# A change to a kernel

A Trainium2 kernel in Tile. Each change is traced through the code before it is run; then its result is given, and at the end why.

## The inputs

From the reference program:

~~~python
D_MODEL = 1024
BATCH = 1
SEQ = 512
DEPTH = 1
N_MEM = 256
D_FF = 2816
D_CONV = D_MODEL
CONV_WIDTH = 31
D_SGU = D_MODEL
SGU_GROUPS = 4
CHUNK = 128
X_HEADS = 4
X_HEAD_DIM = D_MODEL // X_HEADS
D_IN = 2 * D_CONV + 2 * D_SGU + 2 * D_MODEL
EPS_RMS = 1e-6
EPS_LN = 1e-5
kernel_name = "hybrid_conformer_gmlp_memxattn_block"
_drawn_inputs = setup_inputs
def setup_inputs(seed: int = 0) -> dict:
    key = jax.random.key(seed)
    ks = jax.random.split(key, 32)
    def dense(k, shape, fan_in):
        return jax.random.normal(k, shape, jnp.float32) * (fan_in ** -0.5)
    def gain(k, shape):
        return 1.0 + 0.02 * jax.random.normal(k, shape, jnp.float32)
    def small(k, shape):
        return 0.02 * jax.random.normal(k, shape, jnp.float32)
    L = DEPTH
    return {
        "x": jax.random.normal(ks[0], (BATCH, SEQ, D_MODEL), jnp.float32),
        "mem": jax.random.normal(ks[1], (BATCH, N_MEM, D_MODEL), jnp.float32),
        "ffn1_norm": gain(ks[2], (L, D_MODEL)),
        "ffn1_w_gu": dense(ks[3], (L, D_MODEL, 2 * D_FF), D_MODEL),
        "ffn1_w_down": dense(ks[4], (L, D_FF, D_MODEL), D_FF),
        "mix_norm": gain(ks[5], (L, D_MODEL)),
        "w_in": dense(ks[6], (L, D_MODEL, D_IN), D_MODEL),
        "b_in": small(ks[7], (L, D_IN)),
        "conv_w": dense(ks[8], (L, CONV_WIDTH, D_CONV), CONV_WIDTH),
        "conv_b": small(ks[9], (L, D_CONV)),
        "conv_ln_g": gain(ks[10], (L, D_CONV)),
        "conv_ln_b": small(ks[11], (L, D_CONV)),
        "w_a_out": dense(ks[12], (L, D_CONV, D_MODEL), D_CONV),
        "sgu_ln_g": gain(ks[13], (L, D_SGU)),
        "sgu_ln_b": small(ks[14], (L, D_SGU)),
        "sgu_w": dense(ks[15], (L, SGU_GROUPS, CHUNK, CHUNK), CHUNK),
        "sgu_b": gain(ks[16], (L, SGU_GROUPS, CHUNK)),
        "w_b_out": dense(ks[17], (L, D_SGU, D_MODEL), D_SGU),
        "w_out": dense(ks[18], (L, D_MODEL, D_MODEL), D_MODEL),
        "xattn_norm": gain(ks[19], (L, D_MODEL)),
        "mem_norm": gain(ks[20], (L, D_MODEL)),
        "w_q": dense(ks[21], (L, D_MODEL, D_MODEL), D_MODEL),
        "w_kv": dense(ks[22], (L, D_MODEL, 2 * D_MODEL), D_MODEL),
        "w_o": dense(ks[23], (L, D_MODEL, D_MODEL), D_MODEL),
        "ffn2_norm": gain(ks[24], (L, D_MODEL)),
        "ffn2_w_gu": dense(ks[25], (L, D_MODEL, 2 * D_FF), D_MODEL),
        "ffn2_w_down": dense(ks[26], (L, D_FF, D_MODEL), D_FF),
        "final_norm": gain(ks[27], (D_MODEL,)),
    }
def setup_inputs(seed=0):
    import zlib
    import numpy as np
    out = dict(_drawn_inputs(seed))
    spreads = {}
    factors = {'ffn1_norm': 6.219,
     'mix_norm': 4.545,
     'b_in': 4.824,
     'conv_b': 16.87,
     'conv_ln_g': 49.438,
     'conv_ln_b': 47.773,
     'sgu_ln_g': 21.979,
     'sgu_ln_b': 22.479,
     'sgu_b': 8.0,
     'xattn_norm': 8.0,
     'mem_norm': 8.0,
     'ffn2_norm': 24.282,
     'final_norm': 30.436}
    for name, (base, spread) in spreads.items():
        noise = np.random.default_rng([zlib.crc32(name.encode()), seed]).standard_normal(out[name].shape)
        drawn = base * np.exp(spread * noise) if base else spread * noise
        out[name] = __import__('jax').numpy.asarray(drawn.astype(out[name].dtype))
    for name, factor in factors.items():
        out[name] = (out[name] * factor).astype(out[name].dtype)
    return out
~~~

## The kernel

This version passes the check below. Parts that the changes do not touch are left out, as marked.

~~~python
import math
from collections import deque
from contextlib import ExitStack
import concourse.bass as bass
import concourse.tile as tile
from concourse import mybir
from concourse.masks import make_identity
from concourse._compat import with_exitstack
F32 = mybir.dt.float32
F32R = mybir.dt.float32r
AF = mybir.ActivationFunctionType
ALU = mybir.AluOpType
PSUM = bass.MemoryType.PSUM
P = 128
D = 1024
T = 512
NM = 256
DT = D // P
TT = T // P
MT = NM // P
DFF = 2816
FT = DFF // P
CW = 31
GROUPS = 4
GD = D // GROUPS
HEADS = 4
HD = D // HEADS
EPS_RMS = 1e-6
EPS_LN = 1e-5
HT2 = T // 2
NPL = 6
NPAIR = FT - NPL
CHUNKS = ((0, 2), (2, 4), (4, 6), (6, 8), (8, 11))
MM_US, SPLIT_US, OP_US = 0.65, 1.14, 0.66
VECS = [("ffn1_norm", 8), ("mix_norm", 8), ("xattn_norm", 8), ("mem_norm", 8), ("ffn2_norm", 8),
# ... lines 36 to 41 left out
NV = _o
VW = 416
@with_exitstack
def conformer_layer(ctx: ExitStack, tc: tile.TileContext, xT, memT, vecs, rows, w_gp1, w_gs1, w_dn1, w_in_f, w_in_t,
                    w_a, w_b, sgu_wT, w_out, w_q, w_k, w_v, w_o, w_gp2, w_gs2, w_dn2, outT):
    nc = tc.nc
    V, S, G, PE = nc.vector, nc.scalar, nc.gpsimd, nc.tensor
    const = ctx.enter_context(tc.tile_pool(name="const", bufs=1))
    per = ctx.enter_context(tc.tile_pool(name="per", bufs=1))
    ps = ctx.enter_context(tc.tile_pool(name="ps", bufs=6, space=PSUM))
    ps2 = ctx.enter_context(tc.tile_pool(name="ps2", bufs=2, space=PSUM))
    vec = const.tile([P, VW], F32, name="vec")
    h = const.tile([P, DT, T], F32, name="h")
    ident = const.tile([P, P], F32, name="ident")
    ones = const.tile([P, P], F32, name="ones")
    avg = const.tile([P, P], F32, name="avg")
    mhalf = vec[:, NV:NV + TT]
    make_identity(nc, ident)
    G.memset(ones, 1.0)
    G.memset(avg, 1.0 / D)
    G.memset(mhalf, -0.5)
    per.tile([P, 24], F32, name="fill")
    pool = {}
    evs = [7]
    def stage(stack, sizes, n_ev):
        for name in sizes:
            pool[name] = stack.enter_context(tc.tile_pool(name=name, bufs=1, reuse_waits="tile"))
        evs[0] = n_ev
    def col(name, i):
        return vec[:, VOFF[name] + i:VOFF[name] + i + 1]
    def ev(name, n=T, dt=F32):
        return pool["tmp"].tile([P, n], dt, tag="ev", name=name, bufs=evs[0])
    def wfetch(srcs, name):
        raw = pool["wpool"].tile([P, 1024], F32, tag="raw", name=name, bufs=4)
        n = 0
        for src in srcs:
            m = src.shape[1] * src.shape[2]
            nc.sync.dma_start(out=raw[:, n:n + m], in_=src.rearrange("p k c -> p (k c)"))
            n += m
        return raw[:, :n]
    def wsplit(raw, c, name):
        n = raw.shape[1]
        hi = pool["wpool"].tile([P, 1024], F32R, tag="whi", name=name + "h", bufs=3)[:, :n]
        lo = pool["wpool"].tile([P, 1024], F32R, tag="wlo", name=name + "l", bufs=3)[:, :n]
        S.copy(out=hi, in_=raw)
        V.tensor_tensor(out=lo, in0=raw, in1=hi.bitcast(F32), op=ALU.subtract)
        return hi.rearrange("p (k c) -> p k c", c=c), lo.rearrange("p (k c) -> p k c", c=c)
    def wload(src, name):
        return wsplit(wfetch([src], name), src.shape[2], name)
    def mm3(out, whi, wlo, ahi, alo, start, stop):
        PE.matmul(out, whi, ahi, start=start, stop=False)
        PE.matmul(out, whi, alo, start=False, stop=False)
        PE.matmul(out, wlo, ahi, start=False, stop=stop)
    soon, later = deque(), deque()
    room = [None]
    def spend(us):
        if room[0] is not None:
            room[0] = min(room[0], 4.0) - us
            while (soon or later) and room[0] > 0:
                steps = soon or later
                used = next(steps[0], None)
                if used is None:
                    steps.popleft()
                    continue
                room[0] -= used
                if steps is later and len(steps) > 1:
                    steps[0], steps[1] = steps[1], steps[0]
    def finish(steps):
        while steps:
            for _ in steps.popleft():
                pass
    def new_ps(name):
        return ps.tile([P, T], F32, tag="mm", name=name)
    def part(acc, wsrc, ahi, alo, k0, k1, name):
        nk = wsrc.shape[1]
        whi, wlo = wload(wsrc[:, k0:k1, :], f"{name}w{k0}")
        for k in range(k0, k1):
            mm3(acc, whi[:, k - k0, :], wlo[:, k - k0, :], ahi[k], alo[k], k == 0, k == nk - 1)
        spend(SPLIT_US - MM_US * (k1 - k0) * acc.shape[1] / T)
    def linear(wsrc, ahi, alo, name, n=T):
        nk = wsrc.shape[1]
        acc = new_ps(name)[:, :n]
        for k0 in range(0, nk, 8):
            part(acc, wsrc, ahi, alo, k0, min(nk, k0 + 8), name)
        return acc
    def linear_pair(wsrcs, ahi, alo, name):
        accs = [new_ps(f"{name}{i}") for i in range(2)]
        for k0 in range(0, DT, DT // 2):
            ks = slice(k0, k0 + DT // 2)
            whi, wlo = wsplit(wfetch([w[:, ks, :] for w in wsrcs], f"{name}w{k0}"), P, f"{name}w{k0}")
            for k in range(k0, k0 + DT // 2):
                for i in range(2):
                    c = i * DT // 2 + k - k0
                    mm3(accs[i], whi[:, c, :], wlo[:, c, :], ahi[k], alo[k], k == 0, k == DT - 1)
        return accs
    def linear_rows(wsrc, ahi, alo, ntok, name):
        nk = wsrc.shape[1]
        accs = [new_ps(f"{name}{t}") for t in range(ntok)]
        for k0 in range(0, nk, 2):
            whi, wlo = wload(wsrc[:, k0:k0 + 2, :], f"{name}w{k0}")
            for k in (k0, k0 + 1):
                for t in range(ntok):
                    a_h, a_l = ahi[k][:, t * P:(t + 1) * P], alo[k][:, t * P:(t + 1) * P]
                    PE.matmul(accs[t], a_h, whi[:, k - k0, :], start=k == 0, stop=False)
                    PE.matmul(accs[t], a_h, wlo[:, k - k0, :], start=False, stop=False)
                    PE.matmul(accs[t], a_l, whi[:, k - k0, :], start=False, stop=k == nk - 1)
            spend(SPLIT_US - MM_US * 2 * ntok)
        return accs
    def split(hi, lo, src):
        S.copy(out=hi, in_=src)
        V.tensor_tensor(out=lo, in0=src, in1=hi.bitcast(F32), op=ALU.subtract)
    def split_scaled(hi, lo, src, g):
        S.activation(hi, src, AF.Copy, scale=g)
        V.scalar_tensor_tensor(out=lo, in0=src, scalar=g, in1=hi.bitcast(F32), op0=ALU.mult, op1=ALU.subtract)
    def add_square(acc, src, first):
        if first:
            S.activation(acc, src, AF.Square)
        else:
            sq = ev("sq", acc.shape[1])
            S.activation(sq, src, AF.Square)
            V.tensor_tensor(out=acc, in0=acc, in1=sq, op=ALU.add)
    def pow_mhalf(ms, n, name):
        r = per.tile([P, TT], F32, tag="rcol", name=name, bufs=3)[:, :n]
        G.tensor_tensor(out=r, in0=ms, in1=mhalf[:, :n], op=ALU.pow)
        return r
    def rstat(accs, n, eps, name, copy=True):
        nt = n // P
        pc = ps2.tile([P, T], F32, tag="st", name=name + "c")[:, :nt]
        for t in range(nt):
            for i, acc in enumerate(accs):
                PE.matmul(pc[:, t:t + 1], acc[:, t * P:(t + 1) * P], avg[:, 0:1], start=i == 0, stop=i == len(accs) - 1)
        ms = per.tile([P, TT], F32, tag="ms", name=name + "m", bufs=2)[:, :nt]
        V.tensor_scalar(out=ms, in0=pc, scalar1=eps, scalar2=None, op0=ALU.add)
        rc = pow_mhalf(ms, nt, name + "r")
        dg = ev(name + "d", n)
        for t in range(nt):
            V.tensor_scalar(out=dg[:, t * P:(t + 1) * P], in0=ident, scalar1=rc[:, t:t + 1], scalar2=None, op0=ALU.mult)
        pb = ps2.tile([P, T], F32, tag="st", name=name + "b")[:, :n]
        PE.matmul(pb, ones, dg, start=True, stop=True)
        if not copy:
            return rc, pb
        rb = per.tile([P, n], F32, tag=f"rb{n}", name=name + "rb", bufs=1)
        S.copy(out=rb, in_=pb)
        return rc, rb
    def new_acc(name):
        return per.tile([P, T], F32, tag="acc", name=name, bufs=1)
    def slot(name, dt=F32):
        return pool["big"].tile([P, T], dt, tag="s", name=name, bufs=50)
    def pair(name):
        return slot(name + "h", F32R), slot(name + "l", F32R)
    def add_half(m, pd, ts=slice(0, T)):
        V.scalar_tensor_tensor(out=h[:, m, ts], in0=pd, scalar=0.5, in1=h[:, m, ts], op0=ALU.mult, op1=ALU.add)
    FFN_POOLS = ("xops", "wp", "wt", "wr", "wtt", "fp", "tmp")
    def raw2(name):
        return pool["wr"].tile([P, 2048], F32, tag="r", name=name, bufs=2)
    def tt(name):
        return pool["wtt"].tile([P, 1024], F32R, tag="t", name=name, bufs=8)
    def pt6(name, dt=F32R):
        return pool["wp"].tile([P, 1536], dt, tag="p", name=name, bufs=4)
    def t8(name):
        return pool["wt"].tile([P, 2048], F32, tag="t", name=name, bufs=1)
    def f4(name):
        return pool["fp"].tile([P, 2, T], F32R, tag="f", name=name, bufs=6)
    def b128(t):
        return t.rearrange("p (k c) -> p k c", c=P)
    def plain_x():
        his = [f4(f"xh{i}") for i in range(4)]
        los = [pt6(f"xl{i}") for i in range(3)]
        return [his[k // 2][:, k % 2, :] for k in range(DT)], [los[k // 3][:, k % 3 * T:(k % 3 + 1) * T] for k in range(DT)]
    def plain_split(raw, name, src=None):
        hi, lo = tt(name + "h"), tt(name + "l")
        if src is None:
            split(hi, lo, raw)
        else:
            S.copy(out=hi, in_=raw)
            S.activation(lo, raw, AF.Copy, scale=-1.0)
            G.dma_start(out=lo, in_=src, accum_op=ALU.add)
        return b128(hi), b128(lo)
    def plain_mm(accs, w, xh, xl, kh, ks, gu=(0, 1)):
        whi, wlo = w
        for i in gu:
            for k in ks:
                kk = kh * 4 + k
                mm3(accs[i], whi[:, i * 4 + k, :], wlo[:, i * 4 + k, :], xh[kk], xl[kk], kk == 0, kk == DT - 1)
    def plain_up(w_gp, j, xh, xl, by_dma):
        raw = raw2(f"pw{j}")
        nc.sync.dma_start(out=raw, in_=w_gp[j])
        accs = [new_ps(f"pl{j}{i}") for i in range(2)]
        for kh in range(2):
            s = slice(kh * 1024, (kh + 1) * 1024)
            w = plain_split(raw[:, s], f"pw{j}{kh}", w_gp[j][:, s] if by_dma else None)
            plain_mm(accs, w, xh, xl, kh, range(4))
        return accs
    def plain_f(accs, rb, fd, i):
        pg, pu = accs
        g1 = ev("g1")
        u1 = ev("u1")
        if rb is not None:
            V.tensor_tensor(out=g1, in0=pg, in1=rb, op=ALU.mult)
            S.activation(g1, g1, AF.Silu)
            V.tensor_tensor(out=u1, in0=pu, in1=rb, op=ALU.mult)
            V.tensor_tensor(out=u1, in0=g1, in1=u1, op=ALU.mult)
        else:
            S.activation(g1, pg, AF.Silu)
            V.tensor_tensor(out=u1, in0=pu, in1=g1, op=ALU.mult)
        split(fd[0][:, i, :], fd[1][:, i, :], u1)
    OPS = ("a11", "a21", "a12", "a22", "m7", "m6", "m5", "m3")
    def normed(g, rb, tf, pf):
        x, src = [], []
        for i in range(4):
            if i < 2:
                la, lb = tf[:, i * 1024:i * 1024 + T], tf[:, i * 1024 + T:(i + 1) * 1024]
            elif i == 2:
                la, lb = pf[:, :T], pf[:, T:1024]
            else:
                la, lb = pf[:, 1024:], ev("lb")
            for t, k in ((la, 2 * i), (lb, 2 * i + 1)):
                V.scalar_tensor_tensor(out=t, in0=h[:, k, :], scalar=col(g, k), in1=rb, op0=ALU.mult, op1=ALU.mult)
            hi, lo = (pool["xops"].tile([P, 8 * HT2], F32R, tag="x", name=f"x{c}{i}", bufs=8) for c in "hl")
            if i < 3:
                lab = tf[:, i * 1024:(i + 1) * 1024] if i < 2 else pf[:, :1024]
                split(hi[:, :1024], lo[:, :1024], lab)
            else:
                split(hi[:, :T], lo[:, :T], la)
                split(hi[:, T:1024], lo[:, T:1024], lb)
            x.append((hi, lo))
            src.append((la, lb))
        return x, src
    def operands(x, src):
        out = []
        for (hi, lo), (la, lb) in zip(x, src):
            a11, a21, a12, a22 = la[:, :HT2], la[:, HT2:], lb[:, :HT2], lb[:, HT2:]
            ma, mb = ev("ma"), ev("mb")
            m7, m6, s1, r = ma[:, :HT2], ma[:, HT2:], mb[:, :HT2], mb[:, HT2:]
            V.tensor_tensor(out=m7, in0=a11, in1=a21, op=ALU.subtract)
            V.tensor_tensor(out=s1, in0=a21, in1=a22, op=ALU.subtract)
            V.tensor_tensor(out=m6, in0=s1, in1=a11, op=ALU.subtract)
            V.tensor_tensor(out=r, in0=a12, in1=m6, op=ALU.add)
            split(hi[:, 4 * HT2:6 * HT2], lo[:, 4 * HT2:6 * HT2], ma)
            nh, nl = hi[:, 6 * HT2:], lo[:, 6 * HT2:]
            S.activation(nh, mb, AF.Copy, scale=-1.0)
            V.scalar_tensor_tensor(out=nl, in0=mb, scalar=-1.0, in1=nh.bitcast(F32), op0=ALU.mult, op1=ALU.subtract)
            out.append({n: (hi[:, c * HT2:(c + 1) * HT2], lo[:, c * HT2:(c + 1) * HT2]) for c, n in enumerate(OPS)})
        return out
    def strassen_w(src, name):
        raw = raw2(name)
        nc.sync.dma_start(out=raw, in_=src)
        ph, pl = pt6(name + "ph"), pt6(name + "pl")
        n = 1536
        S.copy(out=ph, in_=raw[:, :n])
# ... lines 292 to 310 left out
        return out
    def prod(bank, w, x, nm, start):
        wn, xn = nm
        whi, wlo = w[wn]
        for i in range(4):
            ahi, alo = x[i][xn]
            PE.matmul(bank, whi[:, i, :], ahi, start=start and i == 0, stop=False, skip_group_check=True)
            PE.matmul(bank, whi[:, i, :], alo, start=False, stop=False, skip_group_check=True)
            PE.matmul(bank, wlo[:, i, :], ahi, start=False, stop=i == 3, skip_group_check=True)
    def strassen_double(srcs, x, name):
        bx, by, bv, bz = (new_ps(name + c) for c in "xyvz")
        a, b, v, z = (ev(name + "s" + c) for c in "abvz")
        for i, src in enumerate(srcs):
# ... lines 324 to 335 left out
        S.copy(out=z, in_=bz)
# ... lines 337 to 341 left out
    def double_f(srcs, x, fd, name):
        c11, c21, n12, n22 = strassen_double(srcs, x, name)
        for half, (u, g) in enumerate(((c11, n12), (c21, n22))):
            S.activation(g, g, AF.Silu, scale=-1.0)
            V.tensor_tensor(out=u, in0=u, in1=g, op=ALU.mult)
            s = slice(half * HT2, (half + 1) * HT2)
            u3 = u.rearrange("p (i t) -> p i t", i=2)
            split(fd[0][:, :, s], fd[1][:, :, s], u3)
    def new_f(d):
        return f4(f"fh{d}"), f4(f"fl{d}")
    def down_w(w_dn, q, c0, c1, name):
        nk = (c1 - c0) * 2
        per_block = 1024 // (nk * P)
        raw = raw2(name)[:, :2 * nk * P]
# ... lines 356 to 365 left out
    def down_mm(out, w, fds, ks, ts=slice(0, T)):
        nk = 2 * len(fds)
        for k in ks:
            fh, fl = fds[k // 2]
            mm3(out, w[0][:, k, :], w[1][:, k, :], fh[:, k % 2, ts], fl[:, k % 2, ts], k == 0, k == nk - 1)
    def down(w_dn, ci, fs, done, last=None):
        c0, c1 = CHUNKS[ci]
        fds = [fs[d] for d in range(c0, c1)]
        nk = 2 * (c1 - c0)
        for q in range(DT // 2):
            w = down_w(w_dn, q, c0, c1, f"dn{ci}{q}")
            if last is not None and q == DT // 2 - 1:
                pd = new_ps(f"d{ci}{2 * q}")
                down_mm(pd, w[0], fds, range(nk))
                add_half(2 * q, pd)
                done(2 * q)
                last(w[1], fds, nk)
                continue
            pds = [new_ps(f"d{ci}{2 * q + i}") for i in range(2)]
            for ks in (range(0, nk - 2), range(nk - 2, nk)):
                for i in range(2):
                    down_mm(pds[i], w[i], fds, ks)
            for i in range(2):
                add_half(2 * q + i, pds[i])
                done(2 * q + i)
    def ffn(firsts, g, acc, nm, w_gp, w_gs, w_dn, done, last=None):
        tf, pf = t8("xf"), pt6("xg", F32)
        _, rb = rstat([acc], T, EPS_RMS, nm)
        x, src = normed(g, rb, tf, pf)
        xh, xl = ([x[k // 2][c][:, k % 2 * T:(k % 2 + 1) * T] for k in range(DT)] for c in range(2))
        fs = {0: new_f(0)}
        for j in range(2):
            plain_f(firsts[j], rb, fs[0], j)
        for j in range(2, NPL):
            if j % 2 == 0:
                fs[j // 2] = new_f(j // 2)
            plain_f(plain_up(w_gp, j, xh, xl, True), None, fs[j // 2], j % 2)
            if j == 2:
                ops = operands(x, src)
        after = {2: 0, 4: 1, 6: 2, 8: 3}
        if NPL // 2 - 1 in after:
            down(w_dn, after[NPL // 2 - 1], fs, lambda m: None)
        for d in range(NPL // 2, FT // 2):
            fs[d] = new_f(d)
            j = 2 * d - NPL
            double_f([w_gs[j], w_gs[j + 1]], ops, fs[d], f"s{d}")
            if d in after:
                down(w_dn, after[d], fs, lambda m: None)
        down(w_dn, len(CHUNKS) - 1, fs, done, last)
    with ExitStack() as stack:
        stage(stack, FFN_POOLS, 7)
        HF = DT // 2
        xh, xl = plain_x()
        raws = [raw2(f"first{j}") for j in range(2)]
        for k in range(DT):
            nc.sync.dma_start(out=h[:, k, :], in_=xT[:, k, :])
            if k == 0:
                nc.sync.dma_start(out=vec[:, :NV], in_=vecs)
            if k % 2 == 0:
                j, kh = k // 2 % 2, k // HF
                s = slice(kh * 1024, (kh + 1) * 1024)
                nc.sync.dma_start(out=raws[j][:, s], in_=w_gp1[j][:, s])
        firsts = [[new_ps(f"f{j}{i}") for i in range(2)] for j in range(2)]
        ws = {}
        for k in range(DT):
            split_scaled(xh[k], xl[k], h[:, k, :], col("ffn1_norm", k))
            kh, kk = k // HF, k % HF
            if kk < 2:
                ws[kk] = plain_split(raws[kk][:, kh * 1024:(kh + 1) * 1024], f"fw{kk}{kh}")
            if kk == 0:
                continue
            for j in range(2):
                plain_mm(firsts[j], ws[j], xh, xl, kh, (0, 1) if kk == 1 else (kk,))
        acc = new_acc("acc0")
        for k in range(DT):
            add_square(acc, h[:, k, :], k == 0)
        accs = [acc]
        def done1(m):
            if m == 0:
                accs[0] = new_acc("acc1")
            add_square(accs[0], h[:, m, :], m == 0)
        ffn(firsts, "ffn1_norm", acc, "n1", w_gp1, w_gs1, w_dn1, done1)
        acc = accs[0]
    middle = ctx.enter_context(ExitStack())
    stage(middle, ("wpool", "xp", "big", "tmp"), 5)
    xhi = pool["xp"].tile([P, DT, T], F32R, name="xhi")
    xlo = pool["xp"].tile([P, DT, T], F32R, name="xlo")
    xh = [xhi[:, k, :] for k in range(DT)]
    xl = [xlo[:, k, :] for k in range(DT)]
    def split_x(m, g):
        split_scaled(xhi[:, m, :], xlo[:, m, :], h[:, m, :], col(g, m))
    def prep(m, g, acc):
        split_x(m, g)
        add_square(acc, h[:, m, :], m == 0)
    mh, ml = [], []
    macc = per.tile([P, NM], F32, tag="macc", name="macc", bufs=1)
    def mem_operands(k0):
        raw = wfetch([memT[:, k0:k0 + HF, :]], f"mem{k0}")
        for k in range(HF):
            if k % 2 == 0:
                hi, lo = pair(f"m{k0 + k}")
            c = slice(k % 2 * NM, (k % 2 + 1) * NM)
            m = raw[:, k * NM:(k + 1) * NM]
            split_scaled(hi[:, c], lo[:, c], m, col("mem_norm", k0 + k))
            add_square(macc, m, k0 + k == 0)
            mh.append(hi[:, c])
            ml.append(lo[:, c])
    for k0 in range(0, DT, HF):
        mem_operands(k0)
    mrc, mrb = rstat([macc], NM, EPS_RMS, "nm")
    kts = []
    def key(m):
        if m % 2 == 0:
            kts.append(slot(f"kt{m}"))
        pk = linear(w_k[m], mh, ml, f"pk{m}", n=NM)
        V.tensor_tensor(out=kts[-1][:, m % 2 * NM:(m % 2 + 1) * NM], in0=pk, in1=mrb, op=ALU.mult)
        spend(OP_US / 2)
    for m in range(6):
        key(m)
        if m == 1:
            _, rb = rstat([acc], T, EPS_RMS, "n2")
            for k in range(DT):
                t = ev("xn")
                V.scalar_tensor_tensor(out=t, in0=h[:, k, :], scalar=col("mix_norm", k), in1=rb, op0=ALU.mult,
                                       op1=ALU.mult)
                split(xh[k], xl[k], t)
    csum = slot("csum")
    aps, cv, done = [], {}, []
    def conv(i):
        c = slot(f"cv{i}")
        cv[i] = c
        for back in range(CW):
            o, w = c[:, back:], col("conv_w", i * CW + CW - 1 - back)
            if back == 0:
                S.activation(o, aps[i], AF.Identity, scale=w, bias=col("conv_b", i))
            else:
                V.scalar_tensor_tensor(out=o, in0=aps[i][:, :T - back], scalar=w, in1=o, op0=ALU.mult, op1=ALU.add)
                yield OP_US
        done.append(c)
        if len(done) > 1:
            V.tensor_tensor(out=csum, in0=done[0] if len(done) == 2 else csum, in1=c, op=ALU.add)
        yield OP_US
    room[0] = 0
    for i in range(DT):
        pv = linear(w_in_f[i], xh, xl, f"av{i}")
        pg = linear(w_in_f[DT + i], xh, xl, f"ag{i}")
        g1 = ev("ag1")
        S.activation(g1, pg, AF.Sigmoid, bias=col("b_in", 8 + i))
        ap = slot(f"ap{i}")
        V.scalar_tensor_tensor(out=ap, in0=pv, scalar=col("b_in", i), in1=g1, op0=ALU.add, op1=ALU.mult)
        aps.append(ap)
        spend(OP_US)
        later.append(conv(i))
    wsr = slot("wsr")
    nc.gpsimd.dma_start(out=wsr, in_=sgu_wT.rearrange("s g t -> s (g t)"))
    wsr3 = wsr.rearrange("s (g t) -> s g t", g=GROUPS)
    G.affine_select(out=wsr3, in_=wsr3, compare_op=ALU.is_ge, fill=0.0, base=0, pattern=[[0, GROUPS], [1, P]],
                    channel_multiplier=-1)
    wsh, wsl = pair("ws")
    split(wsh, wsl, wsr)
    def row(i, half, name):
        t = slot(name)
        nc.gpsimd.dma_start(out=t, in_=rows[i:i + 1, half * T:(half + 1) * T].partition_broadcast(P))
        return t
    def token_major(which):
        out = [[None, None] for _ in range(TT)]
        for half in range(2):
            br = row(which, half, f"br{which}{half}")
            accs = linear_rows(w_in_t[2 * which + half], xh, xl, TT, f"r{which}{half}")
            for t in range(TT):
                o = slot(f"uv{which}{half}{t}")
                V.tensor_tensor(out=o, in0=accs[t], in1=br, op=ALU.add)
                S.activation(o, o, AF.Gelu_apprx_tanh)
                out[t][half] = o
            spend(TT * OP_US)
        return out
    vb = token_major(1)
    gr = [row(2, i, f"gr{i}") for i in range(2)]
    bb = [row(3, i, f"bb{i}") for i in range(2)]
    def norm_v():
        for t in range(TT):
            st = pool["tmp"].tile([P, 2, 6], F32, tag="st6", name="st", bufs=2)
            for half in range(2):
                V.bn_stats(out=st[:, half, :], in_=vb[t][half])
                yield OP_US
            mv = pool["tmp"].tile([P, 2], F32, tag="mv", name="mv", bufs=2)
            V.bn_aggr(out=mv, in_=st)
            va = pool["tmp"].tile([P, 1], F32, tag="va", name="va", bufs=2)
            V.tensor_scalar(out=va, in0=mv[:, 1:2], scalar1=EPS_LN, scalar2=None, op0=ALU.add)
            rs = pow_mhalf(va, 1, "rs")
            for half in range(2):
                V.scalar_tensor_tensor(out=vb[t][half], in0=vb[t][half], scalar=mv[:, 0:1], in1=gr[half],
                                       op0=ALU.subtract, op1=ALU.mult)
                yield OP_US
            for half in range(2):
                V.scalar_tensor_tensor(out=vb[t][half], in0=vb[t][half], scalar=rs, in1=bb[half], op0=ALU.mult,
                                       op1=ALU.add)
                yield OP_US
    soon.append(norm_v())
    ub = token_major(0)
    def split_v(half, t):
        vh, vl = pair("v")
        split(vh, vl, vb[t][half])
        spend(OP_US)
        return vh, vl
    def mix(half, t, vh, vl):
        pm = new_ps("pm")
        for g2 in range(2):
            gs = slice(g2 * GD, (g2 + 1) * GD)
            ws = slice((2 * half + g2) * P, (2 * half + g2 + 1) * P)
            mm3(pm[:, gs], wsh[:, ws], wsl[:, ws], vh[:, gs], vl[:, gs], True, True)
        for g2 in range(2):
            gs = slice(g2 * GD, (g2 + 1) * GD)
            V.scalar_tensor_tensor(out=ub[t][half][:, gs], in0=pm[:, gs], scalar=col("sgu_b", 2 * half + g2),
                                   in1=ub[t][half][:, gs], op0=ALU.add, op1=ALU.mult)
        spend(OP_US)
    obh, obl = [], []
    def transposed_u(k):
        pt = ps2.tile([P, T], F32, tag="st", name="pt")
        for t in range(TT):
            PE.transpose(pt[:, t * P:(t + 1) * P], ub[t][k // 4][:, (k % 4) * P:(k % 4 + 1) * P], ident)
        hi, lo = pair(f"ob{k}")
        split(hi, lo, pt)
        obh.append(hi)
        obl.append(lo)
        spend(OP_US)
    vts = [[None, None], [None, None]]
    def value(half):
        accs = linear_rows(w_v[half], mh, ml, MT, f"pv{half}")
        for t in range(MT):
            vts[t][half] = slot(f"vt{half}{t}")
            S.activation(vts[t][half], accs[t], AF.Copy, scale=mrc[:, t:t + 1])
    finish(soon)
    nv = split_v(0, 0)
    sgb = {}
    def gate_b(m):
        pg = linear(w_in_f[3 * DT + m], xh, xl, f"gb{m}")
        sgb[m] = slot(f"sgb{m}")
        S.activation(sgb[m], pg, AF.Sigmoid, bias=col("b_in", 24 + m))
    rest = [lambda m=m: key(m) for m in range(6, DT)] + [lambda m=m: gate_b(m) for m in range(DT - 2)]
    for m in range(DT):
        if m < len(rest):
            rest[m]()
        v = nv
# ... lines 610 to 618 left out
    for m in range(DT):
        py = linear(w_b[m], obh, obl, f"yb{m}")
        V.tensor_tensor(out=sgb[m], in0=py, in1=sgb[m], op=ALU.mult)
        spend(OP_US)
    def gate_a(m):
        pg = linear(w_in_f[2 * DT + m], xh, xl, f"ga{m}")
        g1 = slot(f"sga{m}")
        S.activation(g1, pg, AF.Sigmoid, bias=col("b_in", 16 + m))
        return g1
    finish(later)
    room[0] = None
    pmean = ps2.tile([P, T], F32, tag="st", name="pmean")
    PE.matmul(pmean, avg, csum, start=True, stop=True)
    mean = ev("mean")
    S.copy(out=mean, in_=pmean)
    csq = new_acc("csq")
    for i in range(DT):
        V.tensor_tensor(out=cv[i], in0=cv[i], in1=mean, op=ALU.subtract)
        add_square(csq, cv[i], i == 0)
    _, rln = rstat([csq], T, EPS_LN, "nc")
    sga = [gate_a(m) for m in range(DT)]
    for half in range(2):
        value(half)
    aah, aal = [], []
    for i in range(DT):
        V.tensor_tensor(out=cv[i], in0=cv[i], in1=rln, op=ALU.mult)
        y = ev("lny")
        S.activation(y, cv[i], AF.Identity, scale=col("conv_ln_g", i), bias=col("conv_ln_b", i))
        sg = ev("lns")
        S.activation(sg, y, AF.Sigmoid)
        V.tensor_tensor(out=y, in0=y, in1=sg, op=ALU.mult)
        hi, lo = pair(f"aa{i}")
        split(hi, lo, y)
        aah.append(hi)
        aal.append(lo)
    mgh, mgl = [], []
    py01 = linear_pair([w_a[0], w_a[1]], aah, aal, "ya")
    for m in range(DT):
        py = py01[m] if m < 2 else linear(w_a[m], aah, aal, f"ya{m}")
        g1 = ev("ga1")
        V.tensor_tensor(out=g1, in0=py, in1=sga[m], op=ALU.mult)
        V.tensor_tensor(out=g1, in0=g1, in1=sgb[m], op=ALU.add)
        hi, lo = pair(f"mg{m}")
        split(hi, lo, g1)
        mgh.append(hi)
        mgl.append(lo)
    for m in range(DT):
        po = linear(w_out[m], mgh, mgl, f"o{m}")
        if m == 0:
            acc = new_acc("acc2")
        V.tensor_tensor(out=h[:, m, :], in0=po, in1=h[:, m, :], op=ALU.add)
        prep(m, "xattn_norm", acc)
    rc, rb = rstat([acc], T, EPS_RMS, "n3")
    acc = new_acc("acc3")
    oh, ol = [], []
    scale = 1.0 / math.sqrt(HD)
    HT = HD // P
    kh, kl = [], []
    for i in range(DT // 2):
        hi, lo = pair(f"k{i}")
        split(hi, lo, kts[i])
        for c in (slice(0, NM), slice(NM, 2 * NM)):
            kh.append(hi[:, c])
            kl.append(lo[:, c])
    vh, vl = [[None, None], [None, None]], [[None, None], [None, None]]
    for half in range(2):
        for t in range(MT):
            vh[t][half], vl[t][half] = pair(f"vm{half}{t}")
            split(vh[t][half], vl[t][half], vts[t][half])
    def query(i):
        pq = linear(w_q[i], xh, xl, f"pq{i}")
        t = ev("qt")
        V.tensor_tensor(out=t, in0=pq, in1=rb, op=ALU.mult)
        hi, lo = pair(f"q{i}")
        split(hi, lo, t)
        return hi, lo
    def softmax(hd):
        out = []
        for t2 in range(0, TT, 2):
            sc = ps2.tile([P, 2, NM], F32, tag="st", name="sc")
            for u in range(2):
                ts = slice((t2 + u) * P, (t2 + u + 1) * P)
                for i in range(HT):
                    k = hd * HT + i
                    mm3(sc[:, u, :], q[k][0][:, ts], q[k][1][:, ts], kh[k], kl[k], i == 0, i == HT - 1)
            mx = pool["tmp"].tile([P, 4, 2], F32, tag="mx", name="mx", bufs=4)
            V.reduce_max(out=mx[:, 0, :], in_=sc, axis=mybir.AxisListType.X)
            V.tensor_scalar(out=mx[:, 1, :], in0=mx[:, 0, :], scalar1=-scale, scalar2=None, op0=ALU.mult)
            pr = slot("pr")
            for u in range(2):
                S.activation(pr[:, u * NM:(u + 1) * NM], sc[:, u, :], AF.Exp, scale=scale, bias=mx[:, 1, u:u + 1],
                             accum_out=mx[:, 2, u:u + 1])
            V.reciprocal(out=mx[:, 3, :], in_=mx[:, 2, :])
            for u in range(2):
                e = pr[:, u * NM:(u + 1) * NM]
                V.tensor_scalar(out=e, in0=e, scalar1=mx[:, 3, u:u + 1], scalar2=None, op0=ALU.mult)
                out.append(e)
        return out
    def transposed(pr):
        out = []
        for j in range(MT):
            pt = ps2.tile([P, T], F32, tag="st", name="ptt")
            for t in range(TT):
                PE.transpose(pt[:, t * P:(t + 1) * P], pr[t][:, j * P:(j + 1) * P], ident)
            hi, lo = pair("p")
            split(hi, lo, pt)
            out.append((hi, lo))
        return out
    def weighted(hd, p):
        for i in range(HT):
            k = hd * HT + i
            po = new_ps("po")
            kc = slice(k % 4 * P, (k % 4 + 1) * P)
            for j in range(MT):
                mm3(po, vh[j][k // 4][:, kc], vl[j][k // 4][:, kc], p[j][0], p[j][1], j == 0, j == MT - 1)
            hi, lo = pair(f"oo{k}")
            split(hi, lo, po)
            oh.append(hi)
            ol.append(lo)
    po = [None] * DT
    def attn_out(m, k0, k1):
        if k0 == 0:
            po[m] = new_ps(f"wo{m}")
        part(po[m], w_o[m], oh, ol, k0, k1, f"wo{m}")
        if k1 == DT:
            V.tensor_tensor(out=h[:, m, :], in0=po[m], in1=h[:, m, :], op=ALU.add)
            add_square(acc, h[:, m, :], m == 0)
    q = {}
    def fill(i):
        if i < DT:
            q[i] = query(i)
        elif i == DT:
            attn_out(0, 0, 4)
        else:
            attn_out(i - DT, 0, 6)
    for i in range(3):
        fill(i)
    for hd in range(HEADS):
        pr = softmax(hd)
        fill(2 * hd + 3)
        p = transposed(pr)
        fill(2 * hd + 4)
        weighted(hd, p)
    attn_out(0, 4, 6)
    attn_out(3, 0, 6)
    attn_out(0, 6, 8)
    for m in range(1, 4):
        attn_out(m, 6, 8)
    for m in range(4, DT):
        attn_out(m, 0, 8)
    _, rb = rstat([acc], T, EPS_RMS, "n4")
    middle.close()
    with ExitStack() as stack:
        stage(stack, FFN_POOLS, 7)
        xh, xl = plain_x()
        for k in range(DT):
            split_scaled(xh[k], xl[k], h[:, k, :], col("ffn2_norm", k))
        firsts = [plain_up(w_gp2, j, xh, xl, False) for j in range(2)]
        accs = [acc]
        def done2(m):
            if m == 0:
                accs[0] = new_acc("acc4")
            add_square(accs[0], h[:, m, :], m == 0)
            S.activation(h[:, m, :], h[:, m, :], AF.Copy, scale=col("final_norm", m))
        def last2(w, fds, nk):
            m = DT - 1
            for i in range(2):
# ... lines 786 to 790 left out
                S.activation(sq, h[:, m, ts], AF.Square)
                _, pb = rstat([accs[0][:, ts], sq], HT2, EPS_RMS, f"nf{i}", copy=False)
                S.activation(h[:, m, ts], h[:, m, ts], AF.Copy, scale=col("final_norm", m))
                for m0, m1 in ((0, 3), (3, 6), (6, DT)):
                    V.tensor_tensor(out=h[:, m0:m1, ts], in0=h[:, m0:m1, ts],
                                    in1=pb.unsqueeze(1).to_broadcast([P, m1 - m0, HT2]), op=ALU.mult)
                    nc.sync.dma_start(out=outT[:, m0:m1, ts], in_=h[:, m0:m1, ts])
        ffn(firsts, "ffn2_norm", acc, "n4", w_gp2, w_gs2, w_dn2, done2, last2)
def kernel(**inputs):
    import numpy as np
    import concourse.bacc as bacc
    from concourse.bass_utils import run_bass_kernel_spmd
    a = {k: np.asarray(v) for k, v in inputs.items()}
    def feat(v, n):
        return v.reshape(n, P).T
    def cols(w):
        k, n = w.shape
        return np.ascontiguousarray(w.reshape(k // P, P, n // P, P).transpose(2, 1, 0, 3))
    def wide(w):
        k, n = w.shape
        return np.ascontiguousarray(w.reshape(k // P, P, n // T, T).transpose(2, 1, 0, 3))
    def col_tiles(w):
        k, n = w.shape
        return w.reshape(k // P, P, n // P, P).transpose(1, 0, 2, 3)
    def plain_pairs(w):
        t = col_tiles(w)
        return np.ascontiguousarray(np.stack([
            np.stack([t[:, kh * 4:kh * 4 + 4, n] for kh in range(2) for n in (j, FT + j)], axis=1)
            .reshape(P, 2048) for j in range(NPL)]))
    def strassen_pairs(w):
        t = col_tiles(w)
        return np.ascontiguousarray(np.stack([
            np.stack([t[:, 0::2, FT + j], t[:, 1::2, FT + j], t[:, 1::2, j], t[:, 0::2, j]], axis=1).reshape(P, 2048)
            for j in range(NPL, FT)]))
    def down_pairs(w):
        t = col_tiles(w)
        return np.ascontiguousarray(np.stack([
            np.concatenate([t[:, 2 * c0:2 * c1, n].reshape(P, -1) for c0, c1 in CHUNKS for n in (2 * q, 2 * q + 1)], axis=1)
            for q in range(DT // 2)]))
    def tokT(x):
        n = x.shape[0]
        return np.ascontiguousarray(x.reshape(n, DT, P).transpose(2, 1, 0))
# ... lines 833 to 861 left out
    args = [nc.dram_tensor(n, v.shape, F32, kind="ExternalInput").ap() for n, v in arrays.items()]
    out = nc.dram_tensor("outT", [P, DT, T], F32, kind="ExternalOutput").ap()
# ... lines 864 to 869 left out
~~~

## The check

Each version is built for the chip and then run in the instruction-level simulator with its race detector on. The run must end, and the outputs must be finite and agree with the reference within bounds. A version can fail by a data race, a semaphore race, a deadlock, NaN or inf, wrong values, a read of memory that it has not written, or a refusal by the build. The simulator fills memory that was never written with NaN and refuses most reads of bytes that still belong to an earlier tile. Tile gives a tile its slot at its first write; tiles of one tag take their slots in the order in which the code first writes them, while other ready work may be reordered; a deadlock over slots is found when the kernel is built. The race detector takes semaphore waits and drains, with what follows from them, as order. Queue order serves between TensorE's matmuls and transposes, except in the row-tile case below; on another engine it does not order a compute instruction's write after an earlier compute instruction's read, whatever the distance. It also counts as data races, when nothing orders them, two engines on one PSUM bank and 32-partition quadrant, reads included; two matmuls from different row tiles of one tiling mode into one bank and quadrant; and two Pool instructions in which different Q7 cores both read or both write the same 16 partitions, the cores being counted from each operand's start partition. A wait on an engine's compute instruction covers its earlier compute instructions. Most reads of SBUF or PSUM bytes last written under another tensor's name are refused, padding included.

## Change 1, to the kernel above

~~~diff
--- before.py
+++ after.py
@@ -164,7 +164,7 @@
         r = per.tile([P, TT], F32, tag="rcol", name=name, bufs=3)[:, :n]
         G.tensor_tensor(out=r, in0=ms, in1=mhalf[:, :n], op=ALU.pow)
         return r
-    def rstat(accs, n, eps, name, copy=True):
+    def rstat_cols(accs, n, eps, name):
         nt = n // P
         pc = ps2.tile([P, T], F32, tag="st", name=name + "c")[:, :nt]
         for t in range(nt):
@@ -176,22 +176,28 @@
         dg = ev(name + "d", n)
         for t in range(nt):
             V.tensor_scalar(out=dg[:, t * P:(t + 1) * P], in0=ident, scalar1=rc[:, t:t + 1], scalar2=None, op0=ALU.mult)
+        return rc, dg
+    def rstat_rows(dg, n, name, copy=True):
         pb = ps2.tile([P, T], F32, tag="st", name=name + "b")[:, :n]
         PE.matmul(pb, ones, dg, start=True, stop=True)
         if not copy:
-            return rc, pb
+            return pb
         rb = per.tile([P, n], F32, tag=f"rb{n}", name=name + "rb", bufs=1)
         S.copy(out=rb, in_=pb)
-        return rc, rb
+        return rb
+    def rstat(accs, n, eps, name, copy=True):
+        rc, dg = rstat_cols(accs, n, eps, name)
+        return rc, rstat_rows(dg, n, name, copy)
     def new_acc(name):
         return per.tile([P, T], F32, tag="acc", name=name, bufs=1)
-    def slot(name, dt=F32):
-        return pool["big"].tile([P, T], dt, tag="s", name=name, bufs=50)
-    def pair(name):
-        return slot(name + "h", F32R), slot(name + "l", F32R)
+    SLOTS = {"big": 26, "late": 16, "mp": 8}
+    def slot(name, dt=F32, of="big"):
+        return pool[of].tile([P, T], dt, tag="s", name=name, bufs=SLOTS[of])
+    def pair(name, of="big"):
+        return slot(name + "h", F32R, of), slot(name + "l", F32R, of)
     def add_half(m, pd, ts=slice(0, T)):
         V.scalar_tensor_tensor(out=h[:, m, ts], in0=pd, scalar=0.5, in1=h[:, m, ts], op0=ALU.mult, op1=ALU.add)
-    FFN_POOLS = ("xops", "wp", "wt", "wr", "wtt", "fp", "tmp")
+    FFN_POOLS = ("xops", "wt", "wp", "wr", "wtt", "fp", "tmp")
     def raw2(name):
         return pool["wr"].tile([P, 2048], F32, tag="r", name=name, bufs=2)
     def tt(name):
@@ -223,7 +229,7 @@
             for k in ks:
                 kk = kh * 4 + k
                 mm3(accs[i], whi[:, i * 4 + k, :], wlo[:, i * 4 + k, :], xh[kk], xl[kk], kk == 0, kk == DT - 1)
-    def plain_up(w_gp, j, xh, xl, by_dma):
+    def plain_up(w_gp, j, xh, xl, by_dma, between=None):
         raw = raw2(f"pw{j}")
         nc.sync.dma_start(out=raw, in_=w_gp[j])
         accs = [new_ps(f"pl{j}{i}") for i in range(2)]
@@ -231,6 +237,8 @@
             s = slice(kh * 1024, (kh + 1) * 1024)
             w = plain_split(raw[:, s], f"pw{j}{kh}", w_gp[j][:, s] if by_dma else None)
             plain_mm(accs, w, xh, xl, kh, range(4))
+            if kh == 0 and between is not None:
+                between()
         return accs
     def plain_f(accs, rb, fd, i):
         pg, pu = accs
@@ -388,20 +396,21 @@
             for i in range(2):
                 add_half(2 * q + i, pds[i])
                 done(2 * q + i)
-    def ffn(firsts, g, acc, nm, w_gp, w_gs, w_dn, done, last=None):
+    def ffn(firsts, g, rb, w_gp, w_gs, w_dn, done, last=None):
         tf, pf = t8("xf"), pt6("xg", F32)
-        _, rb = rstat([acc], T, EPS_RMS, nm)
         x, src = normed(g, rb, tf, pf)
         xh, xl = ([x[k // 2][c][:, k % 2 * T:(k % 2 + 1) * T] for k in range(DT)] for c in range(2))
-        fs = {0: new_f(0)}
-        for j in range(2):
-            plain_f(firsts[j], rb, fs[0], j)
-        for j in range(2, NPL):
+        fs = {}
+        ops = None
+        for j in range(NPL):
             if j % 2 == 0:
                 fs[j // 2] = new_f(j // 2)
+            if j < len(firsts):
+                plain_f(firsts[j], rb, fs[j // 2], j % 2)
+                continue
+            if ops is None:
+                ops = operands(x, src)
             plain_f(plain_up(w_gp, j, xh, xl, True), None, fs[j // 2], j % 2)
-            if j == 2:
-                ops = operands(x, src)
         after = {2: 0, 4: 1, 6: 2, 8: 3}
         if NPL // 2 - 1 in after:
             down(w_dn, after[NPL // 2 - 1], fs, lambda m: None)
@@ -427,27 +436,31 @@
                 nc.sync.dma_start(out=raws[j][:, s], in_=w_gp1[j][:, s])
         firsts = [[new_ps(f"f{j}{i}") for i in range(2)] for j in range(2)]
         ws = {}
+        acc = new_acc("acc0")
         for k in range(DT):
             split_scaled(xh[k], xl[k], h[:, k, :], col("ffn1_norm", k))
+            add_square(acc, h[:, k, :], k == 0)
             kh, kk = k // HF, k % HF
             if kk < 2:
                 ws[kk] = plain_split(raws[kk][:, kh * 1024:(kh + 1) * 1024], f"fw{kk}{kh}")
             if kk == 0:
                 continue
+            if k == DT - 2:
+                dg = rstat_cols([acc], T, EPS_RMS, "n1")[1]
             for j in range(2):
                 plain_mm(firsts[j], ws[j], xh, xl, kh, (0, 1) if kk == 1 else (kk,))
-        acc = new_acc("acc0")
-        for k in range(DT):
-            add_square(acc, h[:, k, :], k == 0)
+                if k == DT - 1 and j == 0:
+                    rb = rstat_rows(dg, T, "n1")
+        firsts.append(plain_up(w_gp1, 2, xh, xl, True))
         accs = [acc]
         def done1(m):
             if m == 0:
                 accs[0] = new_acc("acc1")
             add_square(accs[0], h[:, m, :], m == 0)
-        ffn(firsts, "ffn1_norm", acc, "n1", w_gp1, w_gs1, w_dn1, done1)
+        ffn(firsts, "ffn1_norm", rb, w_gp1, w_gs1, w_dn1, done1)
         acc = accs[0]
     middle = ctx.enter_context(ExitStack())
-    stage(middle, ("wpool", "xp", "big", "tmp"), 5)
+    stage(middle, ("wpool", "late", "mp", "xp", "big", "tmp"), 5)
     xhi = pool["xp"].tile([P, DT, T], F32R, name="xhi")
     xlo = pool["xp"].tile([P, DT, T], F32R, name="xlo")
     xh = [xhi[:, k, :] for k in range(DT)]
@@ -463,7 +476,7 @@
         raw = wfetch([memT[:, k0:k0 + HF, :]], f"mem{k0}")
         for k in range(HF):
             if k % 2 == 0:
-                hi, lo = pair(f"m{k0 + k}")
+                hi, lo = pair(f"m{k0 + k}", "mp")
             c = slice(k % 2 * NM, (k % 2 + 1) * NM)
             m = raw[:, k * NM:(k + 1) * NM]
             split_scaled(hi[:, c], lo[:, c], m, col("mem_norm", k0 + k))
@@ -600,7 +613,7 @@
     sgb = {}
     def gate_b(m):
         pg = linear(w_in_f[3 * DT + m], xh, xl, f"gb{m}")
-        sgb[m] = slot(f"sgb{m}")
+        sgb[m] = slot(f"sgb{m}", of="late")
         S.activation(sgb[m], pg, AF.Sigmoid, bias=col("b_in", 24 + m))
     rest = [lambda m=m: key(m) for m in range(6, DT)] + [lambda m=m: gate_b(m) for m in range(DT - 2)]
     for m in range(DT):
@@ -622,7 +635,7 @@
         spend(OP_US)
     def gate_a(m):
         pg = linear(w_in_f[2 * DT + m], xh, xl, f"ga{m}")
-        g1 = slot(f"sga{m}")
+        g1 = slot(f"sga{m}", of="late")
         S.activation(g1, pg, AF.Sigmoid, bias=col("b_in", 16 + m))
         return g1
     finish(later)
@@ -731,7 +744,7 @@
             kc = slice(k % 4 * P, (k % 4 + 1) * P)
             for j in range(MT):
                 mm3(po, vh[j][k // 4][:, kc], vl[j][k // 4][:, kc], p[j][0], p[j][1], j == 0, j == MT - 1)
-            hi, lo = pair(f"oo{k}")
+            hi, lo = pair(f"oo{k}", "late")
             split(hi, lo, po)
             oh.append(hi)
             ol.append(lo)
@@ -766,14 +779,16 @@
         attn_out(m, 6, 8)
     for m in range(4, DT):
         attn_out(m, 0, 8)
-    _, rb = rstat([acc], T, EPS_RMS, "n4")
     middle.close()
     with ExitStack() as stack:
         stage(stack, FFN_POOLS, 7)
         xh, xl = plain_x()
         for k in range(DT):
             split_scaled(xh[k], xl[k], h[:, k, :], col("ffn2_norm", k))
-        firsts = [plain_up(w_gp2, j, xh, xl, False) for j in range(2)]
+        stat = []
+        firsts = [plain_up(w_gp2, 0, xh, xl, False, lambda: stat.append(rstat_cols([acc], T, EPS_RMS, "n4")[1]))]
+        firsts.append(plain_up(w_gp2, 1, xh, xl, False, lambda: stat.append(rstat_rows(stat[0], T, "n4"))))
+        rb = stat[1]
         accs = [acc]
         def done2(m):
             if m == 0:
@@ -795,7 +810,7 @@
                     V.tensor_tensor(out=h[:, m0:m1, ts], in0=h[:, m0:m1, ts],
                                     in1=pb.unsqueeze(1).to_broadcast([P, m1 - m0, HT2]), op=ALU.mult)
                     nc.sync.dma_start(out=outT[:, m0:m1, ts], in_=h[:, m0:m1, ts])
-        ffn(firsts, "ffn2_norm", acc, "n4", w_gp2, w_gs2, w_dn2, done2, last2)
+        ffn(firsts, "ffn2_norm", rb, w_gp2, w_gs2, w_dn2, done2, last2)
 def kernel(**inputs):
     import numpy as np
     import concourse.bacc as bacc
~~~

### Trace

1. The hunks, in order.
- `rstat` splits into `rstat_cols` (`pc` in `ps2` tag "st", `ms`, `rc`, `dg` in tag "ev") and `rstat_rows` (`pb` in "st", `rb` in tag `rb{n}`).
- `slot` and `pair` take a pool: "big" 26 slots (formerly 50), "late" 16, "mp" 8. The total stays 50.
- `FFN_POOLS` swaps "wt" and "wp".
- `plain_up` gains the callback `between`, after `kh == 0`.
- `ffn` receives `rb`, tests `j < len(firsts)` in its loop over `NPL`, and calls `operands` before the first own `plain_up`.
- First FFN: `add_square` moves into the `k` loop, `rstat_cols` runs at `k == DT - 2`, `rstat_rows` at `k == DT - 1, j == 0`, and a third entry joins `firsts` (tag "mm").
- The middle stage opens "late" and "mp".
- Memory operands go to "mp"; `sgb`, `sga` and `oo` go to "late".
- The "n4" statistic moves from the middle stage and from `ffn` into two `between` callbacks.

2. Does the "n1" statistic see all eight squares? `DT = 8`, so `k == DT - 2` is `k = 6`. In that trip the code has run `add_square(acc, h[:, k, :], k == 0)` for k = 0..6. `kk = 2`, so neither `kk < 2` nor `continue` applies, and `rstat_cols([acc], T, EPS_RMS, "n1")` reads `acc` through the `pc` matmuls. The add for k = 7 is written in the next trip, after that read, so Tile orders it behind the read. The sum holds 7 of 8 feature blocks while `avg` is still `1.0 / D`. The mean square is about 7/8 of the true one and `rb` is about sqrt(8/7) = 1.069 times too large. `rb` scales `normed` and `plain_f` for every hidden unit of the first FFN. If the version ran, its values would be finite and wrong.

3. Tag "mp", 8 slots. `mem_operands` runs for k0 = 0, 4, and calls `pair` at k = 0, 2: 4 pairs, 8 tiles. No ninth tile asks for a slot, so 8 suffice.

4. Tag "late", 16 slots. `sgb` takes up to 8, `sga` 8: 16. Both are last read in the loop `V.tensor_tensor(out=g1, in0=py, in1=sga[m], ...)` and `in1=sgb[m]`, which needs no "late" tile. The 8 pairs `oo{k}` (16 tiles) are first written in `weighted`, after that loop, and fit exactly.

5. Tag "big", 26 slots: which tiles are live, in code order?
- `key(m)` for m = 0, 2, 4: `kt0`, `kt2`, `kt4`. Their last read is `split(hi, lo, kts[i])` in the attention part. Count 3.
- `ap0..ap7`: each lives until `conv(i)` ends, then is freed.
- `cv{i}`: live until the `aa{i}` loop after `finish(later)`. `csum`: until `pmean`.
- `wsr` is freed after `split(wsh, wsl, wsr)`; `wsh`, `wsl` live until the last `mix`. Count 2.
- `token_major(1)`: `vb`, 8 tiles, live until `split_v`, which comes after `finish(soon)`.
- `gr`, `bb`: 4 tiles, live until `norm_v` has handled t = 3.
- `token_major(0)`: `ub`, 8 tiles, plus `br00`, `br01`.

6. Count at the end of `token_major(0)`. For every i whose `aps[i]` exists, one of `ap{i}` and `cv{i}` is live: `ap{i}` is last read by the `back = 30` step, which accumulates into `cv{i}`, already written at `back == 0`. That gives at least 8 tiles whatever the interleave of `spend`. The floor when the last `ub` tile `uv013` is first written: kt 3 + ap/cv 8 + `wsh`,`wsl` 2 + `vb` 8 + `ub` 8 + `br01` 1 = 30. `br01` is live since it is `in1` of that same add. `csum` adds one more once two convolutions are done. `gr` and `bb` are left out of the floor. 30 exceeds 26.

7. Can a release break the jam? Tiles of the tag are first written in code order, so nothing later can overtake.
- `kt*` need `pair(f"k{i}")`, "big" tiles written much later.
- `vb` are released only by `split(vh, vl, vb[t][half])`, whose outputs `pair("v")` are "big" tiles written after all `ub`.
- `wsh`, `wsl` and `ub` wait on `mix`, which reads those `v` pairs.
- `cv{i}` wait on `aa{i}`, later still; `ap{i}` can only be traded for `cv{i}`.
Held without `ub`: 3 + 8 + 2 + 8 = 21. Five slots remain. Half 0 takes `br00` and four `ub` tiles (26), then frees `br00` (25). `br01` takes the 26th. `uv010` finds no slot, at the latest. The omitted lines 610 to 618 come after this point and cannot change the count. The slot requests form a cycle, found when the kernel is built.

8. Space. Middle stage: 26 + 16 + 8 = 50 slots of 2 KiB, 100 KiB as before. The FFN pools keep their sizes in another order. No growth.

9. PSUM tag "mm", 6 slots. `firsts[0]`, `firsts[1]` hold 4 banks and `plain_up(w_gp1, 2, ...)` takes 2: 6 live. They are released by `plain_f(firsts[j], rb, ...)`, before `pl30` is requested at j = 3. Tag "st", 2 slots: `pc` then `pb`, the latter freed by `S.copy(out=rb, in_=pb)`. Both fit.

10. Tag "f", 6 slots. `plain_x` holds 4 (`xh0..3`), last read by the matmuls of the third first. `new_f(0)` takes 2. `new_f(1)` at j = 2 needs two `xh` slots, freed once those matmuls end; they depend on "r" and "t" slots released by earlier splits and matmuls. Tag "p", 4 slots: 3 `xl` plus `xg`. No cycle there. The third first uses un-normalised `xh`, `xl` and gets `rb` in `plain_f`, which is consistent.

11. Tag "ev", 7 slots. `dg` lives from k = 6 to k = 7 beside one `sq`. `src` keeps one `lb` until `operands`, which takes `ma`, `mb` per i and frees them in the same trip. It fits.

12. Second FFN. `acc` ("acc3") is complete after `attn_out(7, 0, 8)`, before the callbacks. `stat[0]` is `dg`, `stat[1]` is `rb`, so `rb = stat[1]` is right. `ev` resolves to the new "tmp" pool, since `stage` ran first. `done2` writes "acc4" only after `acc3` has been read.

13. Not printed: `down_w`, `last2`, `strassen_double`, `strassen_w` and `kernel` in part; the finding does not rest on them.

14. Weighing. Two faults follow from the printed lines. The slot shortage in "big" (floor of 30 against 26, steps 6 and 7) holds on every schedule and is met at build time, before any instruction runs. The missing eighth square (step 2) would give wrong values only in a run. The forecast is a deadlock over slots reported by the build.

Verdict before the run: it deadlocks (chance of passing: 1 in 100).

### Result

The version deadlocked.

~~~text
DeadlockException: Deadlock detected!
Tile uv003_4781 (needed by I-4782, InstTensorTensor from kernel.py::550) is waiting for a slot of tag 's' of pool 'big' (bufs=26); all of that tag's slots are held by ap5_4108, ap6_4185, ap7_4265, br00_4604, csum_3645, cv0_3743, cv1_3830, cv2_3989, cv3_4256, cv4_4421, kt0_3400, kt2_3515, kt4_3580, uv000_4772, uv001_4775, uv002_4778, uv100_4425, uv101_4428, uv102_4431, uv103_4434, uv110_4584, uv111_4587, uv112_4590, uv113_4593, wsh_4270, wsl_4271.
Tile gb2w0h_5146 (needed by I-5148, InstTensorCopy from kernel.py::86) is waiting for a slot of tag 'whi' of pool 'wpool' (bufs=3); all of that tag's slots are held by gb0w0h_5049, gb1w0h_5096, pk7w0h_5004.
Tile gb6w0_5373 (needed by I-5374, InstDMACopy from kernel.py::79) is waiting for a slot of tag 'raw' of pool 'wpool' (bufs=4); all of that tag's slots are held by gb2w0_5144, gb3w0_5203, gb4w0_5261, gb5w0_5319.
If the tiles on a line above must be live at the same time, raise bufs= for their tag or give some of them another tag.
  line 879, in kernel: with tile.TileContext(nc, schedule_with_timeline_sim=True) as tc:
~~~

## Trying a fix

Steps 6 and 7 found it: with `csum`, the 26 holders of tag 's' in 'big' leave `uv003` none, and the 'whi' and 'raw' lines follow. The repair respreads tiles over 50 slots, later `ob` and `mg` included. Step 2's missing square is mended too.

~~~diff
--- before.py
+++ after.py
@@ -446,5 +446,5 @@
             if kk == 0:
                 continue
-            if k == DT - 2:
+            if k == DT - 1:
                 dg = rstat_cols([acc], T, EPS_RMS, "n1")[1]
             for j in range(2):
@@ -535,8 +535,8 @@
     G.affine_select(out=wsr3, in_=wsr3, compare_op=ALU.is_ge, fill=0.0, base=0, pattern=[[0, GROUPS], [1, P]],
                     channel_multiplier=-1)
-    wsh, wsl = pair("ws")
+    wsh, wsl = pair("ws", "late")
     split(wsh, wsl, wsr)
     def row(i, half, name):
-        t = slot(name)
+        t = slot(name, of="late")
         nc.gpsimd.dma_start(out=t, in_=rows[i:i + 1, half * T:(half + 1) * T].partition_broadcast(P))
         return t
@@ -547,5 +547,5 @@
             accs = linear_rows(w_in_t[2 * which + half], xh, xl, TT, f"r{which}{half}")
             for t in range(TT):
-                o = slot(f"uv{which}{half}{t}")
+                o = slot(f"uv{which}{half}{t}", of="late" if which == 1 else "big")
                 V.tensor_tensor(out=o, in0=accs[t], in1=br, op=ALU.add)
                 S.activation(o, o, AF.Gelu_apprx_tanh)
@@ -598,5 +598,5 @@
         for t in range(TT):
             PE.transpose(pt[:, t * P:(t + 1) * P], ub[t][k // 4][:, (k % 4) * P:(k % 4 + 1) * P], ident)
-        hi, lo = pair(f"ob{k}")
+        hi, lo = pair(f"ob{k}", "late" if k < 4 else "big")
         split(hi, lo, pt)
         obh.append(hi)
@@ -672,5 +672,5 @@
         V.tensor_tensor(out=g1, in0=py, in1=sga[m], op=ALU.mult)
         V.tensor_tensor(out=g1, in0=g1, in1=sgb[m], op=ALU.add)
-        hi, lo = pair(f"mg{m}")
+        hi, lo = pair(f"mg{m}", "mp" if m < 4 else "late")
         split(hi, lo, g1)
         mgh.append(hi)
~~~

Strict counts: 'big' peaks at 26 with `v` pairs and one starting convolution, 24 at `aa7`, 24 in attention. 'late' holds 15 during `token_major` and likely at most 16 in the partly left-out mixing loop; `mg` fits 'mp' and freed 'late' slots. Space stays at 50 slots. The n1 statistic now follows all eight squares. The left-out order of `transposed_u` and the zero margins are the main risk. Chance of passing: 82 in 100.

The patched version passed the check.

The run confirms that no tag jams and values agree; the patched version was not run on a chip. It cures both faults: the shortage by moving tiles inside the same 50 slots, the statistic by reading `acc` after the eighth square. No run tested either hunk alone, and the counts for 'big' and 'late' in the mixing loop rested on left-out lines. The peak of 26 with "one starting convolution" is not shown either: `spend` alternates two convolutions, and each one under way holds its `ap` and its `cv` tile. A count above 26 there would be no jam as long as some tile is released without waiting for a later one of the tag. Given up is one trip of matmuls between `rstat_cols` and `rstat_rows` in the first FFN.

## Why change 1 failed

The deciding rule comes from the check's terms: a tile takes its slot at its first write, and tiles of one tag are first written in code order. Free slots of another pool do not serve it: the message counts only "that tag's slots" of pool 'big'. Before the change one tag of `bufs=50` served the whole middle stage. The build stops while the instructions are being ordered, so no program exists and nothing reaches a chip.

The trace in hindsight. Steps 6 and 7 decided it, and the floor of step 6 holds. Two details of step 7 are off, though its conclusion holds. Its count of 21 left out `csum`, so "Five slots remain" and the fourth `ub` tile of half 0 are false; only its "at the latest" covered that. Its "`cv{i}` wait on `aa{i}`" is inexact: `cv[i]` is last read by `S.activation(y, cv[i], ...)`, before `pair(f"aa{i}")`, and here that read waits, through `csum` and `pmean`, on later `cv` tiles. Step 2's missing eighth square follows from the printed loop, but its wrong values were never run: the build stopped first, and the patched version mends both faults at once.

To carry over. When one tag's slots are split among several pools, count the tiles of each new tag that are live at the busiest write in code order, long-lived sums included, since spare slots in another pool do not help. Where the count exceeds the slots, ask whether every holder's release waits on a tile of that tag still to be written: that is the deadlock. When a statistic moves into a loop, check that every term is added before its read.
